# A change to a kernel

A Trainium2 kernel in raw Bass. Each change is traced through the code before it is run; then its result is given, and at the end why.

## The inputs

From the reference program:

~~~python
D_MODEL = 1024
BATCH = 1
SEQ = 1024
DEPTH = 1
POOL_WIDTH = 256
POOL_GROUPS = 4
POOL_GROUP_DIM = POOL_WIDTH // POOL_GROUPS
POOL_WINDOWS = (2, 4, 8, 16)
GDN_HEADS = 6
GDN_HEAD_DIM = 128
GDN_WIDTH = GDN_HEADS * GDN_HEAD_DIM
D_MIX = POOL_WIDTH + GDN_WIDTH
CONV_WIDTH = 4
CHUNK = 64
D_FF = -(-8 * D_MODEL // (3 * 256)) * 256
IN_COLS = POOL_WIDTH + 4 * GDN_WIDTH + 2 * GDN_HEADS
N_MOD = 6
EPS = 1e-6
kernel_name = 'hybrid_pool_gdn_adaln_block'
_drawn_inputs = setup_inputs
def setup_inputs(seed: int = 0) -> dict:
    key = jax.random.key(seed)
    ks = jax.random.split(key, 20)
    f32 = jnp.float32
    nrm = lambda k, shape, s: jax.random.normal(k, shape, f32) * s
    dt = jnp.exp(jax.random.uniform(ks[7], (DEPTH, GDN_HEADS), f32, np.log(1e-3), np.log(1e-1)))
    return {
        'x': nrm(ks[0], (BATCH, SEQ, D_MODEL), 1.0),
        'c': nrm(ks[1], (BATCH, D_MODEL), 1.0),
        'w_ada': nrm(ks[2], (DEPTH, D_MODEL, N_MOD * D_MODEL), 0.5 * D_MODEL ** -0.5),
        'b_ada': nrm(ks[3], (DEPTH, N_MOD * D_MODEL), 0.01),
        'norm_mix_gain': 1.0 + nrm(ks[4], (DEPTH, D_MODEL), 0.1),
        'w_in': nrm(ks[5], (DEPTH, D_MODEL, IN_COLS), D_MODEL ** -0.5),
        'conv_w': nrm(ks[6], (DEPTH, CONV_WIDTH, 3 * GDN_WIDTH), CONV_WIDTH ** -0.5),
        'a_log': jnp.log(jax.random.uniform(ks[8], (DEPTH, GDN_HEADS), f32, 1.0, 16.0)),
        'dt_bias': dt + jnp.log(-jnp.expm1(-dt)),
        'gdn_norm_gain': 1.0 + nrm(ks[9], (DEPTH, GDN_HEAD_DIM), 0.1),
        'w_pool': nrm(ks[10], (DEPTH, POOL_GROUPS, POOL_GROUP_DIM, POOL_GROUP_DIM), POOL_GROUP_DIM ** -0.5),
        'pool_scale': 1.0 + nrm(ks[11], (DEPTH, POOL_WIDTH), 0.1),
        'w_out': nrm(ks[12], (DEPTH, D_MIX, D_MODEL), D_MIX ** -0.5),
        'norm_ffn_gain': 1.0 + nrm(ks[13], (DEPTH, D_MODEL), 0.1),
        'w_gate_up': nrm(ks[14], (DEPTH, D_MODEL, 2 * D_FF), D_MODEL ** -0.5),
        'w_down': nrm(ks[15], (DEPTH, D_FF, D_MODEL), D_FF ** -0.5),
        'norm_final_gain': 1.0 + nrm(ks[16], (D_MODEL,), 0.1),
    }
def setup_inputs(seed=0):
    import zlib
    import numpy as np
    out = dict(_drawn_inputs(seed))
    spreads = {}
    factors = {'b_ada': 4.99, 'gdn_norm_gain': 3.075, 'pool_scale': 3.764}
    for name, (base, spread) in spreads.items():
        noise = np.random.default_rng([zlib.crc32(name.encode()), seed]).standard_normal(out[name].shape)
        drawn = base * np.exp(spread * noise) if base else spread * noise
        out[name] = __import__('jax').numpy.asarray(drawn.astype(out[name].dtype))
    for name, factor in factors.items():
        out[name] = (out[name] * factor).astype(out[name].dtype)
    return out
~~~

## The kernel

This version passes the check below. Parts that the changes do not touch are left out, as marked.

~~~python
import concourse.bass as bass
from concourse import mybir
from concourse.alu_op_type import AluOpType as ALU
from contextlib import ExitStack
F32 = mybir.dt.float32
F32R = mybir.dt.float32r
BF16 = mybir.dt.bfloat16
I16 = mybir.dt.int16
ACT = mybir.ActivationFunctionType
AX = mybir.AxisListType
P = 128
D_MODEL, SEQ = 1024, 1024
KT = D_MODEL // P
NC = SEQ // P
POOL_W, HEADS, HD = 256, 6, 128
GDN_W = HEADS * HD
# ... lines 17 to 20 left out
EPS = 1e-6
PT = POOL_W // P
QKVT = 3 * GDN_W // P
ZT = GDN_W // P
G3 = 3
GW = G3 * P
HALF = 512
LEVELS = 7
# ... lines 29 to 36 left out
KB = 1024
SBUF_BASE, SBUF_END = 16512, 212832
def settled(eng, value):
    return value if isinstance(value, int) else eng.compute_val(value)
class Chain:
    def __init__(self, eng, sem):
        self.eng, self.sem, self.n, self.dyn, self.n0 = eng, sem, 0, 0, 0
    def link(self, ins):
        self.n += 1
        ins.then_inc(self.sem, 1)
        self.eng.wait_ge(self.sem, self.n + self.dyn)
    def enter(self, trip, per):
        self.n0, self.dyn = self.n, trip * per
    def leave(self, trips, per):
        assert self.n - self.n0 == per, (self.n - self.n0, per)
        self.n, self.dyn = self.n0 + trips * per, 0
def hybrid_block(nc, x, c, w_ada, b_ada, norm_mix_gain, w_in, conv_w, a_log, dt_bias, gdn_gain,
# ... lines 54 to 68 left out
    ident = small("ident", [P])
    tri = small("tri", [P])
    below = small("below", [P])
    ones = small("ones", [P])
    lmask = small("lmask", [LEVELS, P], BF16)
# ... lines 74 to 83 left out
    NSC = 5
    S_BETA, S_G, S_EG, S_ED, S_EL = range(NSC)
    allsc = small("allsc", [NC, NSC, HEADS])
    sc = [small(f"sc{s}", [NSC, HEADS]) for s in range(2)]
    rr = [small(f"rr{s}", [2 * HEADS]) for s in range(2)]
    ssb = small("ssb", [2 * HEADS])
    nbk = small("nbk", [HEADS])
    kdec = small("kdec", [HEADS])
    rq2 = [small(f"rq2{s}", [HEADS]) for s in range(2)]
# ... lines 93 to 103 left out
    gate_m = at("gate_m", B0, [D_MODEL])
# ... lines 105 to 134 left out
    stage = [at(f"stage{s}", E0 + 12 * KB * s, [QKVT + ZT, P]) for s in range(2)]
    pos = [E0 + 24 * KB]
    def temp(name, free=(HEADS, P), dt=F32, alias=None):
        n = 4 * free[0] * free[1]
        o = pos[0] if alias is None else alias
        t = at(name, o, list(free), dt)
        if alias is None:
            pos[0] += n
        return t, o
    Tm, o_T = temp("Tm")
# ... lines 145 to 151 stand in the diff
    QD = [temp(f"QD{s}")[0] for s in range(2)]
    Kd = [temp(f"Kd{s}")[0] for s in range(2)]
    Vb = [temp(f"Vb{s}")[0] for s in range(2)]
    KbT = [temp(f"KbT{s}")[0] for s in range(2)]
    Sm, _ = temp("Sm")
    Rm, _ = temp("Rm")
    om, _ = temp("om")
    y_hi, o_yh = temp("y_hi", (KT, P), F32R)
    y_lo, o_yl = temp("y_lo", (KT, P), F32R)
    xn2, _ = temp("xn2", (KT, P), alias=o_yh)
    junk2, _ = temp("junk2", (KT, P), alias=o_yl)
    xt, _ = temp("xt", (KT, P))
# ... lines 164 to 182 left out
    with ctx:
        ps = ctx.enter_context(nc.psum_tensor("ps", [P, 8, HALF], F32))
        def sem(name):
            return ctx.enter_context(nc.semaphore(name))
        def bank2(b):
            return ps[:, b:b + 2, :].rearrange("p a n -> p (a n)")
        def grp(b):
            return ps[:, b, 0:GW]
        def grp3(b):
            return ps[:, b, 0:GW].rearrange("p (h n) -> p h n", h=G3)
        def bc(t, g):
            return t[:, G3 * g:G3 * g + G3].unsqueeze(2).to_broadcast([P, G3, P])
        def flat(t, g=None):
            v = t[:, :, :] if g is None else t[:, G3 * g:G3 * g + G3, :]
            return v.rearrange("p h n -> p (h n)")
# ... lines 198 to 206 left out
        s_const = sem("constants_ready")
# ... lines 208 to 244 left out
        s_stg = [sem(f"chunk_staged{s}") for s in range(2)]
        s_xin = sem("x_chunk_loaded")
        s_h2st = sem("h2_stored")
        (s_sq, s_ktr, s_vtr, s_ssr, s_rr, s_scc, s_vb, s_kbd, s_kdd, s_kbtr, s_kbT, s_slg, s_arg,
         s_exp, s_e, s_ti, s_kk, s_qk, s_na, s_qd, s_y, s_t, s_utr, s_u, s_xmm, s_xc) = [
            sem(n) for n in (
                "qk_squared", "k_transposed", "v_transposed", "square_sums_read", "norms_ready",
                "chunk_scalars_ready", "v_beta_ready", "k_beta_ready", "k_decay_ready",
                "kb_transposed", "kbT_ready", "decay_weights_ready", "decay_args", "decay_exp",
# ... lines 254 to 259 stand in the diff
                "state_ready", "k_state_product", "q_state_product", "rhs_ready", "o1_copied",
# ... lines 261 to 292 left out
        spill3 = qkvz_d.rearrange("t p n -> p t n")
        @block.sync
        def _(sp):
# ... lines 296 to 338 left out
            for s in range(2):
                sp.wait_ge(s_spill[s], 16 * (QKVT + ZT) // 2)
# ... lines 341 to 348 stand in the diff
            def h2_store(cc):
                sp.wait_ge(s_h2, cc + 1)
                sp.dma_start(h2_d[bass.ds(cc * P, P), :],
                             xt[:, :, :].rearrange("p k n -> p (k n)")).then_inc(s_h2st, 16)
            stage_load(0, 0)
# ... lines 354 to 364 stand in the diff
                x_load(cc)
            with sp.Fori(0, 3) as i:
# ... lines 367 to 420 left out
        def _(pool):
# ... lines 422 to 429 left out
            g.affine_select(out=tri[:, :], in_=one, compare_op=ALU.is_ge, fill=0.0, base=0,
                            pattern=[[1, P]], channel_multiplier=-1)
            g.affine_select(out=below[:, :], in_=one, compare_op=ALU.is_gt, fill=0.0, base=0,
                            pattern=[[-1, P]], channel_multiplier=1).then_inc(s_const, 1)
            ch.link(g.memset(wpb[:, :, :], 0.0))
            for lv in range(LEVELS):
# ... lines 436 to 446 stand in the diff
                for hf in range(2):
                    w = WINDOWS[2 * t + hf]
                    rows = slice(64 * hf, 64 * hf + 64)
# ... lines 450 to 453 left out
            g.memset(seqb[1][:, 0:PAD], 0.0).then_inc(s_const, 1)
# ... lines 455 to 471 left out
            ch.leave(6, 4)
            pool.wait_ge(s_pst, 1)
# ... lines 474 to 499 stand in the diff
                ch.link(g.tensor_tensor(oc[:, 1, :], oc[:, 0, :], epsh[:, :], ALU.add))
                ch.link(g.tensor_tensor(oc[:, 2, :], oc[:, 1, :], mhalf[:, 0:HEADS], ALU.pow))
                ch.link(g.tensor_tensor(oc[:, 3, :], oc[:, 2, :], rr[s][:, 0:HEADS], ALU.mult))
                for gr in range(2):
                    o = om[:, G3 * gr:G3 * gr + G3, :]
                    g.tensor_tensor(o, o, bc(oc[:, 3, :], gr), ALU.mult).then_inc(s_on, 1)
            def r_tail(cc):
# ... lines 507 to 525 stand in the diff
# ... lines 526 to 528 left out
        def _(act):
# ... lines 530 to 618 left out
            a.activation(allsc[:, :, S_ED, :], ps[:, 0, n48:2 * n48].rearrange(
                "p (c h) -> p c h", h=HEADS), ACT.Exp)
            a.activation(allsc[:, :, S_EL, :], ps[:, 0, 2 * n48:3 * n48].rearrange(
                "p (c h) -> p c h", h=HEADS), ACT.Exp).then_inc(s_ex, 1)
# ... lines 623 to 645 stand in the diff
                    a.activation(flat(Xm, gr), grp(2 * gr), ACT.Copy).then_inc(s_xc, 1)
            def r_o1(cc, guard):
                for gr in range(2):
                    act.wait_ge(s_o1, cc * 2 + (gr + 1))
                    if guard:
                        act.wait_ge(s_ylo, cc * 2)
                    a.activation(flat(om, gr), grp(5 + 2 * gr), ACT.Copy).then_inc(s_o1c, 1)
# ... lines 653 to 663 left out
            def r_yhi(cc):
                a.activation(y_hi[:, 0:PT, :], ypool[:, :, bass.ds(cc * P, P)],
                             ACT.Copy).then_inc(s_yhi, 1)
                for gr in range(2):
                    act.wait_ge(s_yf, cc * 2 + (gr + 1))
                    a.activation(y_hi[:, PT + G3 * gr:PT + G3 * gr + G3, :],
                                 om[:, G3 * gr:G3 * gr + G3, :], ACT.Copy).then_inc(s_yhi, 1)
            def r_ssx(cc):
                act.wait_ge(s_h2, cc + 1)
                a.activation(flat(junk2), flat(xt), ACT.Square,
                             accum_out=ssx2[:, 0:1]).then_inc(s_h2sq, 1)
            def r_h2n(cc):
                for h in range(2):
                    act.wait_ge(s_htr, cc * 2 + (h + 1))
# ... lines 678 to 717 stand in the diff
            r_yhi(7)
            r_ssx(7)
            r_h2n(7)
            def f_hi(k):
                act.wait_ge(s_f_hf, k + 1)
                a.activation(h2n_hi[:, k, :], h2n_f[:, k, :], ACT.Copy).then_inc(s_f_hi, 1)
# ... lines 724 to 792 left out
        def _(dve):
# ... lines 794 to 943 left out
            v.tensor_scalar(ssf[:, 0:NC], ps[:, 4, 0:NC], 1.0 / POOL_W, EPS, ALU.mult,
                            ALU.add).then_inc(s_pst, 1)
            dve.wait_ge(s_pmm, 3)
            for t in range(PT):
# ... lines 948 to 950 left out
# ... lines 951 to 999 stand in the diff
# ... lines 1000 to 1006 left out
            def r_state(cc, s):
# ... lines 1008 to 1015 left out
                for gr in range(2):
                    dve.wait_ge(s_o2, cc * 2 + (gr + 1))
                    for n in range(G3):
                        h = G3 * gr + n
                        last = v.scalar_tensor_tensor(
# ... lines 1021 to 1027 stand in the diff
                        "p h n -> p (h n)")
                    v.scalar_tensor_tensor(out=flat(om, gr), in0=grp(5 + 2 * gr),
                                           scalar=cols_b[:, CB_GG:CB_GG + 1], in1=z,
                                           op0=ALU.mult, op1=ALU.mult).then_inc(s_yf, 1)
# ... lines 1032 to 1034 left out
                for gr in range(2):
                    dve.wait_ge(s_yhi, cc * 3 + (gr + 2))
# ... lines 1037 to 1050 stand in the diff
                                ALU.add).then_inc(s_ssx2, 1)
# ... lines 1052 to 1095 stand in the diff
                v.tensor_tensor(u_lo[s][:, :, :], u_raw[s][:, :, :],
# ... lines 1097 to 1166 left out
        def _(pe):
# ... lines 1168 to 1255 left out
            for n, m in enumerate((tri, below, ones)):
                last = t_.matmul(ps[:, 0, n * n48:(n + 1) * n48], m[:, :],
                                 spt[:, 0, :, :].rearrange("p c h -> p (c h)"),
# ... lines 1259 to 1300 stand in the diff
                        last = t_.matmul(ps[:, 2 * gr, n * P:(n + 1) * P],
# ... lines 1302 to 1347 stand in the diff
                        pe.wait_ge(s_h2n, cc * 2)
                    for n in range(G3):
                        h = G3 * gr + n
# ... lines 1351 to 1357 stand in the diff
                                         Sm[:, h, :], start=True, stop=True)
# ... lines 1359 to 1364 stand in the diff
                        last = t_.matmul(ps[:, 4 + 2 * gr, n * P:(n + 1) * P], Um[s][:, h, :],
                                         Rm[:, h, :], start=True, stop=True)
                    last.then_inc(s_vmm, 1)
            def r3(cc, s):
                for gr in range(2):
                    pe.wait_ge(s_v, cc * 2 + (gr + 1))
                    for n in range(G3):
                        h = G3 * gr + n
                        last = t_.matmul(ps[:, 4 + 2 * gr, n * P:(n + 1) * P], Kd[s][:, h, :],
                                         Rm[:, h, :], start=True, stop=True)
                    last.then_inc(s_sd, 1)
                for gr in range(2):
                    pe.wait_ge(s_o1c, cc * 2 + (gr + 1))
                    for n in range(G3):
                        h = G3 * gr + n
                        last = t_.matmul(ps[:, 5 + 2 * gr, n * P:(n + 1) * P], QD[s][:, h, :],
                                         Rm[:, h, :], start=True, stop=True)
                    last.then_inc(s_o2, 1)
# ... lines 1383 to 1389 left out
            def mix(cc, k):
# ... lines 1391 to 1397 stand in the diff
                        last = t_.matmul(ps[:, 4 + 2 * b, :], y[:, k, :],
                                         w[:, k, b * HALF:(b + 1) * HALF],
                                         start=(k == 0 and n == 0),
                                         stop=(k == KT - 1 and n == 2))
                if k == KT - 1:
                    last.then_inc(s_op, 1)
            def r6(cc):
                pe.wait_ge(s_xn2, cc + 1)
                for h in range(2):
                    for n in range(4):
# ... lines 1408 to 1459 stand in the diff
            for k in range(KT):
                mix(7, k)
# ... lines 1462 to 1533 left out
~~~

## The check

Each version is built for the chip and then run in the instruction-level simulator with its race detector on. The run must end, and the outputs must be finite and agree with the reference within bounds. A version can fail by a data race, a semaphore race, a deadlock, NaN or inf, wrong values, a read of memory that it has not written, or a refusal by the build. The simulator fills memory that was never written with NaN and refuses most reads of bytes that still belong to an earlier tile. The race detector takes semaphore waits and drains, with what follows from them, as order. Queue order serves between TensorE's matmuls and transposes, except in the row-tile case below; on another engine it does not order a compute instruction's write after an earlier compute instruction's read, whatever the distance. It also counts as data races, when nothing orders them, two engines on one PSUM bank and 32-partition quadrant, reads included; two matmuls from different row tiles of one tiling mode into one bank and quadrant; and two Pool instructions in which different Q7 cores both read or both write the same 16 partitions, the cores being counted from each operand's start partition. A wait on an engine's compute instruction covers its earlier compute instructions. Most reads of SBUF or PSUM bytes last written under another tensor's name are refused, padding included.

## Change 1, to the kernel above

~~~diff
--- before.py
+++ after.py
@@ -145,7 +145,7 @@
     Xm, o_X = temp("Xm")
     slg, _ = temp("slg", alias=o_T)
     kb, _ = temp("kb", alias=o_X)
-    sqb, _ = temp("sqb", (2 * HEADS, P), alias=o_T)
+    rkt, _ = temp("rkt", alias=o_T)
     Em, _ = temp("Em")
     NA, _ = temp("NA")
     Um = [temp(f"Um{s}")[0] for s in range(2)]
@@ -254,6 +254,11 @@
                 "decay_ready", "inverse_init", "kk_products", "qk_products", "na_ready", "qd_ready",
                 "level_product", "inverse_updated", "inverse_transposed", "u_ready",
                 "level_x_product", "level_x_ready")]
+        s_stz = [sem(f"z_staged{s}") for s in range(2)]
+        s_sums0 = sem("first_square_sums")
+        s_uz = sem("inverse_first_level")
+        s_uf = sem("inverse_complete")
+        s_hm = sem("gated_mix_ready")
         (s_s, s_ks, s_o1, s_r, s_o1c, s_vmm, s_v, s_o2, s_sd, s_o, s_sso, s_on, s_otr, s_yf,
          s_yhi, s_ylo, s_op, s_h2, s_ssx2, s_rst2, s_xn2, s_htr, s_h2n) = [
             sem(n) for n in (
@@ -341,8 +346,11 @@
             sp.wait_ge(s_prs, 2)
             sp.wait_ge(s_gev, 2)
             def stage_load(cc, s):
-                sp.dma_start(stage[s][:, :, :],
-                             spill3[:, :, bass.ds(cc * P, P)]).then_inc(s_stg[s], 16)
+                sp.dma_start(stage[s][:, 0:QKVT, :],
+                             spill3[:, 0:QKVT, bass.ds(cc * P, P)]).then_inc(s_stg[s], 16)
+            def z_load(cc, s):
+                sp.dma_start(stage[s][:, QKVT:, :],
+                             spill3[:, QKVT:, bass.ds(cc * P, P)]).then_inc(s_stz[s], 16)
             def x_load(cc):
                 sp.dma_start(xt[:, :, :].rearrange("p k n -> p (k n)"),
                              x2[bass.ds(cc * P, P), :]).then_inc(s_xin, 16)
@@ -354,11 +362,15 @@
             sp.dma_start(wo_raw[:, :, :],
                          wout.rearrange("(k p) n -> p k n", p=P)).then_inc(s_wo, 16)
             stage_load(1, 1)
+            z_load(0, 0)
+            z_load(1, 1)
             x_load(0)
             def step(cc, s):
-                sp.wait_ge(s_yf, cc * 2)
                 if s is not None:
+                    sp.wait_ge(s_o1, cc * 2)
                     stage_load(cc + 1, s)
+                    sp.wait_ge(s_yf, cc * 2)
+                    z_load(cc + 1, s)
                 h2_store(cc - 1)
                 sp.wait_ge(s_h2st, cc * 16)
                 sp.wait_ge(s_xn2, cc)
@@ -436,11 +448,14 @@
                 b = 1 << lv
                 m = lmask[:, lv, :].rearrange("p (a h r) -> p a h r", h=2, r=b)
                 o = one.rearrange("p (a h r) -> p a h r", h=2, r=b)
-                ch.link(g.affine_select(out=m, in_=o, compare_op=ALU.is_ge, fill=0.0, base=-b,
-                                        pattern=[[-2 * b, P // (2 * b)], [-2 * P, 2], [0, b]],
+                tr = lv in (0, LEVELS - 1)
+                ch.link(g.affine_select(out=m, in_=o, compare_op=ALU.is_ge, fill=0.0,
+                                        base=-2 * P if tr else -b,
+                                        pattern=[[-2 * b, P // (2 * b)],
+                                                 [2 * P if tr else -2 * P, 2], [0, b]],
                                         channel_multiplier=1))
                 ch.link(g.affine_select(out=m, in_=m, compare_op=ALU.is_ge, fill=0.0,
-                                        base=2 * b - 1,
+                                        base=(b if tr else 2 * b) - 1,
                                         pattern=[[2 * b, P // (2 * b)], [0, 2], [0, b]],
                                         channel_multiplier=-1))
             for t in range(PT):
@@ -474,26 +489,36 @@
             g.tensor_tensor(ssf[:, NC:2 * NC], ssf[:, 0:NC], mhalf[:, 0:NC],
                             ALU.pow).then_inc(s_psq, 1)
             pool.wait_ge(s_scr, 1)
-            def p_part(cc, s, first):
+            def norm_root(cc, s):
                 pool.wait_ge(s_ssr, cc + 1)
                 g.tensor_tensor(rr[s][:, :], ssb[:, :], mhalf[:, :], ALU.pow).then_inc(s_rr, 1)
+            def u_init(s):
+                g.tensor_copy(Um[s][:, :, :], ident[:, :].unsqueeze(1).to_broadcast(
+                    [P, HEADS, P])).then_inc(s_ti, 1)
+            def p_slg(cc, s):
+                pool.wait_ge(s_scc, cc + 1)
+                if not (isinstance(cc, int) and cc == 0):
+                    pool.wait_ge(s_xmm, cc * (2 * LEVELS - 2))
                 for gr in range(2):
                     g.tensor_tensor(slg[:, G3 * gr:G3 * gr + G3, :],
                                     below[:, :].unsqueeze(1).to_broadcast([P, G3, P]),
                                     bc(sc[s][:, S_G, :], gr), ALU.mult).then_inc(s_slg, 1)
-                for gr in range(2):
-                    count = settled(pool, cc * 2 + (gr + 1))
-                    pool.wait_ge(s_const, 1)
-                    pool.wait_ge(s_arg, count)
-                    g.tensor_copy(Tm[:, G3 * gr:G3 * gr + G3, :],
-                                  ident[:, :].unsqueeze(1).to_broadcast([P, G3, P])
-                                  ).then_inc(s_ti, 1)
+            def p_e(cc, s):
+                for gr in range(2):
+                    pool.wait_ge(s_arg, cc * 2 + (gr + 1))
+                    last = g.tensor_tensor(rkt[:, G3 * gr:G3 * gr + G3, :],
+                                           tri[:, :].unsqueeze(1).to_broadcast([P, G3, P]),
+                                           bc(rr[s][:, HEADS:], gr), ALU.mult)
+                ch.link(last)
                 for gr in range(2):
                     e = Em[:, G3 * gr:G3 * gr + G3, :]
                     pool.wait_ge(s_exp, cc * 2 + (gr + 1))
-                    ch.link(g.tensor_tensor(e, e, tri[:, :].unsqueeze(1).to_broadcast(
-                        [P, G3, P]), ALU.mult))
-                    g.tensor_tensor(e, e, bc(rr[s][:, HEADS:], gr), ALU.mult).then_inc(s_e, 1)
+                    g.tensor_tensor(e, e, rkt[:, G3 * gr:G3 * gr + G3, :],
+                                    ALU.mult).then_inc(s_e, 1)
+            def r_h2(cc):
+                pool.wait_ge(s_hm, cc + 1)
+                pool.wait_ge(s_xin, cc * 16 + 16)
+                g.tensor_tensor(flat(xt), flat(xt), flat(xn2), ALU.add).then_inc(s_h2, 1)
             def r_part(cc, s):
                 pool.wait_ge(s_sso, cc * 2 + 2)
                 ch.link(g.tensor_tensor(oc[:, 0, :], sso[:, :], rq2[s][:, :], ALU.mult))
@@ -507,19 +532,34 @@
                 pool.wait_ge(s_ssx2, cc + 1)
                 g.tensor_tensor(rst2[:, 0:1], ssx2[:, 1:2], mhalf[:, 0:1],
                                 ALU.pow).then_inc(s_rst2, 1)
-            def body(cc, s):
-                p_part(cc, s, False)
+            def body(cc, s, first=False, last=False):
+                p_slg(cc, s)
+                if not first:
+                    r_tail(cc - 2)
+                p_e(cc, s)
                 r_part(cc - 1, 1 - s)
-                r_tail(cc - 1)
-            p_part(0, 0, True)
-            PER = 2 * (2 + 4)
-            with pool.Fori(0, 3) as i:
-                ch.enter(i, PER)
+                if not last:
+                    norm_root(cc + 1, 1 - s)
+                    u_init(1 - s)
+                r_h2(cc - 1)
+            norm_root(0, 0)
+            u_init(0)
+            u_init(1)
+            p_slg(0, 0)
+            p_e(0, 0)
+            norm_root(1, 1)
+            PER = 2 * (1 + 4)
+            body(1, 1, first=True)
+            body(2, 0)
+            with pool.Fori(1, 3) as i:
+                ch.enter(i - 1, PER)
                 body(i * 2 + 1, 1)
                 body(i * 2 + 2, 0)
-            ch.leave(3, PER)
-            body(7, 1)
+            ch.leave(2, PER)
+            body(7, 1, last=True)
+            r_tail(6)
             r_part(7, 1)
+            r_h2(7)
             r_tail(7)
             for t in range(NC):
                 pool.wait_ge(s_fss, t + 1)
@@ -623,23 +663,26 @@
             def squares(cc, s, dma):
                 act.wait_ge(s_stg[s], dma)
                 if cc is not None:
-                    act.wait_ge(s_u, cc * (2 * LEVELS))
-                a.activation(flat(sqb), stage[s][:, 0:2 * HEADS, :].rearrange(
+                    act.wait_ge(s_qd, cc * 2)
+                    if not (isinstance(cc, int) and cc == 1):
+                        act.wait_ge(s_o2, cc * 2 - 2)
+                a.activation(flat(Em), stage[s][:, HEADS:2 * HEADS, :].rearrange(
+                    "p h n -> p (h n)"), ACT.Square)
+                a.activation(flat(Rm), stage[s][:, 0:HEADS, :].rearrange(
                     "p h n -> p (h n)"), ACT.Square).then_inc(s_sq, 1)
             def p_kbT(cc, s):
                 for gr in range(2):
                     act.wait_ge(s_kbtr, cc * 2 + (gr + 1))
-                    a.activation(flat(KbT[s], gr), grp(2 * gr), ACT.Copy).then_inc(s_kbT, 1)
-            def p_exp(cc, guard):
+                    a.activation(flat(KbT[s], gr), grp(2 * gr + 1), ACT.Copy).then_inc(s_kbT, 1)
+            def p_exp(cc):
                 for gr in range(2):
                     act.wait_ge(s_arg, cc * 2 + (gr + 1))
-                    if guard:
-                        act.wait_ge(s_qd, cc * 2)
-                    a.activation(flat(Em, gr), grp(2 * gr + 1), ACT.Exp).then_inc(s_exp, 1)
+                    a.activation(flat(Em, gr), grp(5 + 2 * gr), ACT.Exp).then_inc(s_exp, 1)
             def level_u(cc, s, lv):
-                for gr in range(2):
-                    act.wait_ge(s_utr, cc * (2 * LEVELS) + (2 * lv + gr + 1))
-                    a.activation(flat(Um[s], gr), grp(2 * gr), ACT.Copy).then_inc(s_u, 1)
+                dst = Tm if lv == 0 else Um[s]
+                for gr in range(2):
+                    act.wait_ge(s_utr, cc * (2 * LEVELS - 2) + (2 * lv + gr + 1))
+                    a.activation(flat(dst, gr), grp(2 * gr), ACT.Copy).then_inc(s_u, 1)
             def level_x(cc, lv):
                 for gr in range(2):
                     act.wait_ge(s_xmm, cc * (2 * LEVELS - 2) + (2 * (lv - 1) + gr + 1))
@@ -678,40 +721,54 @@
                     a.activation(h2n_f[:, 4 * h:4 * h + 4, bass.ds(cc * P, P)],
                                  ps[:, 4 + 2 * h, :].rearrange("p (k n) -> p k n", k=4),
                                  ACT.Copy).then_inc(s_h2n, 1)
-            def body(cc, s, dma):
-                squares(cc, s, dma)
-                r_o1(cc - 1, not (isinstance(cc, int) and cc == 1))
+            def body(cc, s, dma, first=False):
+                if not first:
+                    r_ssx(cc - 2)
+                p_exp(cc)
                 p_kbT(cc, s)
-                p_exp(cc, True)
+                if not first:
+                    r_h2n(cc - 2)
+                level_u(cc, s, 0)
+                r_o1(cc - 1, not first)
+                level_x(cc, 1)
                 r_v(cc - 1)
-                level_u(cc, s, 0)
+                level_u(cc, s, 1)
+                level_x(cc, 2)
+                level_u(cc, s, 2)
                 r_sso(cc - 1)
-                for lv in range(1, LEVELS):
+                level_x(cc, 3)
+                r_yhi(cc - 1)
+                level_u(cc, s, 3)
+                if dma is not None:
+                    squares(cc + 1, 1 - s, dma)
+                for lv in range(4, LEVELS):
                     level_x(cc, lv)
-                    level_u(cc, s, lv)
-                    if lv == 2:
-                        r_yhi(cc - 1)
-                r_ssx(cc - 1)
-                r_h2n(cc - 1)
+                    if lv < LEVELS - 1:
+                        level_u(cc, s, lv)
             def wo_hi_copy(k):
                 a.activation(wo_hi[:, k, :], wo_raw[:, k, :], ACT.Copy).then_inc(s_wohi, 1)
             squares(None, 0, 16)
+            p_exp(0)
             p_kbT(0, 0)
-            p_exp(0, False)
             level_u(0, 0, 0)
             act.wait_ge(s_wo, 16)
             for lv in range(1, LEVELS):
                 level_x(0, lv)
                 for k in ((0, 1) if lv == 1 else (lv,)):
                     wo_hi_copy(k)
-                level_u(0, 0, lv)
+                if lv < LEVELS - 1:
+                    level_u(0, 0, lv)
+                if lv == 3:
+                    squares(1, 1, 16)
             wo_hi_copy(KT - 1)
-            body(1, 1, 16)
+            body(1, 1, 32, True)
             body(2, 0, 32)
             with act.Fori(1, 3) as i:
-                body(i * 2 + 1, 1, i * 16 + 16)
+                body(i * 2 + 1, 1, i * 16 + 32)
                 body(i * 2 + 2, 0, i * 16 + 32)
-            body(7, 1, 64)
+            body(7, 1, None)
+            r_ssx(6)
+            r_h2n(6)
             r_o1(7, True)
             r_v(7)
             r_sso(7)
@@ -951,49 +1008,68 @@
                 last.then_inc(s_prs, 1)
             dve.wait_ge(s_ex, 1)
             v.memset(Sm[:, :, :], 0.0).then_inc(s_scr, 1)
-            def p_head(cc, s):
-                dve.wait_ge(s_vtr, cc * 2 + 2)
+            def square_sums():
+                v.tensor_scalar(ssb[:, :], ps[:, 3, GW:GW + 2 * HEADS], EPS, None,
+                                ALU.add).then_inc(s_ssr, 1)
+            def scalars(cc, s):
+                rk = rr[s][:, HEADS:2 * HEADS]
+                rq = rr[s][:, 0:HEADS]
                 ch.link(v.tensor_copy(sc[s][:, :, :], allsc[:, bass.ds(cc, 1), :, :].rearrange(
                     "p a b h -> p (a b) h")))
-                v.tensor_scalar(ssb[:, :], ps[:, 3, GW:GW + 2 * HEADS], EPS, None,
-                                ALU.add).then_inc(s_ssr, 1)
-                for gr in range(2):
+                dve.wait_ge(s_rr, cc + 1)
+                v.scalar_tensor_tensor(out=nbk[:, :], in0=rk, scalar=-1.0,
+                                       in1=sc[s][:, S_BETA, :], op0=ALU.mult, op1=ALU.mult)
+                ch.link(v.tensor_tensor(kdec[:, :], rk, sc[s][:, S_ED, :], ALU.mult))
+                v.scalar_tensor_tensor(out=rq2[s][:, :], in0=rq,
+                                       scalar=1.0 / HD, in1=rq, op0=ALU.mult,
+                                       op1=ALU.mult).then_inc(s_scc, 1)
+            def p_k(cc, s):
+                for gr in range(2):
+                    dve.wait_ge(s_ktr, cc * 2 + (gr + 1))
+                    v.tensor_tensor(kb[:, G3 * gr:G3 * gr + G3, :], grp3(2 * gr), bc(nbk, gr),
+                                    ALU.mult).then_inc(s_kbd, 1)
+                for gr in range(2):
+                    v.tensor_tensor(Kd[s][:, G3 * gr:G3 * gr + G3, :], grp3(2 * gr),
+                                    bc(kdec, gr), ALU.mult).then_inc(s_kdd, 1)
+            def p_vb(cc, s):
+                for gr in range(2):
+                    dve.wait_ge(s_vtr, cc * 2 + (gr + 1))
                     v.tensor_tensor(Vb[s][:, G3 * gr:G3 * gr + G3, :], grp3(2 * gr + 1),
                                     bc(sc[s][:, S_BETA, :], gr), ALU.mult).then_inc(s_vb, 1)
-            def p_k(cc, s):
-                dve.wait_ge(s_rr, cc + 1)
-                rk = rr[s][:, HEADS:2 * HEADS]
-                rq = rr[s][:, 0:HEADS]
-                v.scalar_tensor_tensor(out=nbk[:, :], in0=rk, scalar=-1.0,
-                                       in1=sc[s][:, S_BETA, :], op0=ALU.mult, op1=ALU.mult)
-                v.scalar_tensor_tensor(out=rq2[s][:, :], in0=rq,
-                                       scalar=1.0 / HD, in1=rq, op0=ALU.mult, op1=ALU.mult)
-                ch.link(v.tensor_tensor(kdec[:, :], rk, sc[s][:, S_ED, :], ALU.mult))
-                for gr in range(2):
-                    v.tensor_tensor(kb[:, G3 * gr:G3 * gr + G3, :], grp3(2 * gr), bc(nbk, gr),
-                                    ALU.mult)
-                    v.tensor_tensor(Kd[s][:, G3 * gr:G3 * gr + G3, :], grp3(2 * gr),
-                                    bc(kdec, gr), ALU.mult).then_inc(s_kdd, 1)
             def p_na(cc, s):
                 for gr in range(2):
+                    dve.wait_ge(s_qk, cc * 2 + (gr + 1))
+                    dve.wait_ge(s_e, cc * 2 + (gr + 1))
+                    v.tensor_tensor(flat(QD[s], gr), grp(5 + 2 * gr), flat(Em, gr),
+                                    ALU.mult).then_inc(s_qd, 1)
+                for gr in range(2):
                     dve.wait_ge(s_kk, cc * 2 + (gr + 1))
-                    dve.wait_ge(s_e, cc * 2 + (gr + 1))
+                    dve.wait_ge(s_ti, cc + 1)
                     v.tensor_tensor(flat(NA, gr), grp(2 * gr), flat(Em, gr),
                                     ALU.mult).then_inc(s_na, 1)
-                for gr in range(2):
-                    dve.wait_ge(s_qk, cc * 2 + (gr + 1))
-                    v.tensor_tensor(flat(QD[s], gr), grp(2 * gr + 1), flat(Em, gr),
-                                    ALU.mult).then_inc(s_qd, 1)
-            def level_t(cc, lv):
-                for gr in range(2):
-                    count = settled(dve, cc * (2 * LEVELS) + (2 * lv + gr + 1))
+            def masked(dst, gr, lv, src):
+                h = slice(G3 * gr, G3 * gr + G3)
+                return v.copy_predicated(dst[:, h, :],
+                                         lmask[:, lv, :].bitcast(I16).unsqueeze(1).to_broadcast(
+                                             [P, G3, P]), src)
+            def level_u0(cc, s):
+                for gr in range(2):
+                    count = settled(dve, cc * 2 + (gr + 1))
+                    dve.wait_ge(s_const, 2)
+                    dve.wait_ge(s_na, count)
+                    masked(Um[s], gr, 0, NA[:, G3 * gr:G3 * gr + G3, :]).then_inc(s_uz, 1)
+            def level_t(cc, s, lv, sums=False):
+                for gr in range(2):
+                    if sums and gr == 1:
+                        dve.wait_ge(s_y, cc * (2 * LEVELS - 2) + (2 * lv))
+                        square_sums()
+                    count = settled(dve, cc * (2 * LEVELS - 2) + (2 * lv + gr - 1))
                     dve.wait_ge(s_const, 2)
                     dve.wait_ge(s_y, count)
-                    if lv == 0:
-                        dve.wait_ge(s_ti, cc * 2 + (gr + 1))
-                    v.copy_predicated(Tm[:, G3 * gr:G3 * gr + G3, :],
-                                      lmask[:, lv, :].bitcast(I16).unsqueeze(1).to_broadcast(
-                                          [P, G3, P]), grp3(2 * gr + 1)).then_inc(s_t, 1)
+                    if lv < LEVELS - 1:
+                        masked(Tm, gr, lv, grp3(2 * gr + 1)).then_inc(s_t, 1)
+                    else:
+                        masked(Um[s], gr, lv, grp3(2 * gr + 1)).then_inc(s_uf, 1)
             def r_rhs(cc, s):
                 for gr in range(2):
                     dve.wait_ge(s_ks, cc * 2 + (gr + 1))
@@ -1021,7 +1097,8 @@
                             out=om[:, h, :], in0=om[:, h, :], scalar=sc[s][:, S_EG, h:h + 1],
                             in1=ps[:, 5 + 2 * gr, n * P:(n + 1) * P], op0=ALU.mult, op1=ALU.add)
                     last.then_inc(s_o, 1)
-            def r_y(cc, s):
+            def r_y(cc, s, z_dma):
+                dve.wait_ge(s_stz[s], z_dma)
                 for gr in range(2):
                     dve.wait_ge(s_otr, cc * 2 + (gr + 1))
                     z = stage[s][:, QKVT + G3 * gr:QKVT + G3 * gr + G3, :].rearrange(
@@ -1037,14 +1114,12 @@
                     r = slice(PT + G3 * gr, PT + G3 * gr + G3)
                     v.tensor_tensor(y_lo[:, r, :], om[:, G3 * gr:G3 * gr + G3, :],
                                     y_hi[:, r, :].bitcast(F32), ALU.subtract).then_inc(s_ylo, 1)
-            def r_h2(cc):
+            def r_hm(cc):
                 dve.wait_ge(s_op, cc + 1)
-                x_ = flat(xt)
                 t_ = flat(xn2)
                 v.tensor_tensor(t_[:, 0:HALF], ps[:, 4, :], gate_m[:, 0:HALF], ALU.mult)
-                ch.link(v.tensor_tensor(t_[:, HALF:], ps[:, 6, :], gate_m[:, HALF:], ALU.mult))
-                dve.wait_ge(s_xin, cc * 16 + 16)
-                v.tensor_tensor(x_, x_, t_, ALU.add).then_inc(s_h2, 1)
+                v.tensor_tensor(t_[:, HALF:], ps[:, 6, :], gate_m[:, HALF:],
+                                ALU.mult).then_inc(s_hm, 1)
             def r_xn(cc):
                 dve.wait_ge(s_h2sq, cc + 1)
                 v.tensor_scalar(ssx2[:, 1:2], ssx2[:, 0:1], 1.0 / D_MODEL, EPS, ALU.mult,
@@ -1052,44 +1127,57 @@
                 dve.wait_ge(s_rst2, cc + 1)
                 v.tensor_scalar(flat(xn2), flat(xt), rst2[:, 0:1], None,
                                 ALU.mult).then_inc(s_xn2, 1)
-            def body(cc, s):
-                p_head(cc, s)
+            def body(cc, s, z_dma, first=False, last=False):
+                p_k(cc, s)
+                if not first:
+                    r_xn(cc - 2)
+                p_na(cc, s)
+                level_u0(cc, s)
+                p_vb(cc, s)
                 r_rhs(cc - 1, 1 - s)
-                p_k(cc, s)
-                p_na(cc, s)
+                level_t(cc, s, 1)
                 r_state(cc - 1, 1 - s)
-                level_t(cc, 0)
-                level_t(cc, 1)
-                level_t(cc, 2)
-                r_y(cc - 1, 1 - s)
-                for lv in range(3, 7):
-                    level_t(cc, lv)
-                r_h2(cc - 1)
-                r_xn(cc - 1)
+                level_t(cc, s, 2)
+                r_y(cc - 1, 1 - s, z_dma)
+                level_t(cc, s, 3)
+                level_t(cc, s, 4, not last)
+                level_t(cc, s, 5)
+                if not last:
+                    scalars(cc + 1, 1 - s)
+                r_hm(cc - 1)
+                level_t(cc, s, 6)
             def wo_lo_sub(k):
                 dve.wait_ge(s_wohi, k + 1)
                 v.tensor_tensor(wo_lo[:, k, :], wo_raw[:, k, :], wo_hi[:, k, :].bitcast(F32),
                                 ALU.subtract).then_inc(s_wosp, 1)
-            p_head(0, 0)
+            dve.wait_ge(s_sums0, 1)
+            square_sums()
+            scalars(0, 0)
             p_k(0, 0)
             p_na(0, 0)
-            level_t(0, 0)
+            level_u0(0, 0)
+            p_vb(0, 0)
             for lv in range(1, LEVELS):
-                level_t(0, lv)
+                level_t(0, 0, lv, lv == 4)
+                if lv == 5:
+                    scalars(1, 1)
                 wo_lo_sub(lv - 1)
             wo_lo_sub(KT - 2)
             wo_lo_sub(KT - 1)
-            PER = 2 * 3
-            with dve.Fori(0, 3) as i:
-                ch.enter(i, PER)
-                body(i * 2 + 1, 1)
-                body(i * 2 + 2, 0)
-            ch.leave(3, PER)
-            body(7, 1)
+            PER = 2 * 2
+            body(1, 1, 16, first=True)
+            body(2, 0, 16)
+            with dve.Fori(1, 3) as i:
+                ch.enter(i - 1, PER)
+                body(i * 2 + 1, 1, i * 16 + 16)
+                body(i * 2 + 2, 0, i * 16 + 16)
+            ch.leave(2, PER)
+            body(7, 1, 64, last=True)
+            r_xn(6)
             r_rhs(7, 1)
             r_state(7, 1)
-            r_y(7, 1)
-            r_h2(7)
+            r_y(7, 1, 64)
+            r_hm(7)
             r_xn(7)
             def u_lo_sub(s, n):
                 dve.wait_ge(s_uhi, n)
@@ -1259,42 +1347,47 @@
                                  start=True, stop=True)
             last.then_inc(s_gmx, 1)
             pe.wait_ge(s_scr, 1)
-            def p_tr(cc, s, dma):
-                pe.wait_ge(s_stg[s], dma)
+            def square_sums(s, cc):
+                pe.wait_ge(s_sq, cc + 1)
+                for h in range(2 * HEADS):
+                    src = Rm if h < HEADS else Em
+                    last = t_.matmul(ps[:, 3, GW + h:GW + h + 1], src[:, h % HEADS, :],
+                                     ones[:, 0:1], start=True, stop=True)
+                return last
+            def p_arg(cc):
+                for gr in range(2):
+                    pe.wait_ge(s_slg, cc * 2 + (gr + 1))
+                    for n in range(G3):
+                        last = t_.matmul(ps[:, 5 + 2 * gr, n * P:(n + 1) * P],
+                                         slg[:, G3 * gr + n, :], tri[:, :], start=True, stop=True)
+                    last.then_inc(s_arg, 1)
+            def p_ktr(cc, s):
                 for gr in range(2):
                     if not (isinstance(cc, int) and cc == 0):
-                        pe.wait_ge(s_u, cc * (2 * LEVELS) + (gr - 1))
+                        pe.wait_ge(s_xc, cc * (2 * LEVELS - 2) + (gr - 1))
                     for n in range(G3):
                         last = t_.transpose(ps[:, 2 * gr, n * P:(n + 1) * P],
                                             stage[s][:, HEADS + G3 * gr + n, :], ident[:, :])
                     last.then_inc(s_ktr, 1)
-                for gr in range(2):
-                    if gr == 1:
-                        pe.wait_ge(s_sq, cc + 1)
-                        for h in range(2 * HEADS):
-                            t_.matmul(ps[:, 3, GW + h:GW + h + 1], sqb[:, h, :], ones[:, 0:1],
-                                      start=True, stop=True)
+            def p_qk(cc, s):
+                for gr in range(2):
+                    pe.wait_ge(s_exp, cc * 2 + (gr + 1))
+                    for n in range(G3):
+                        h = G3 * gr + n
+                        last = t_.matmul(ps[:, 5 + 2 * gr, n * P:(n + 1) * P],
+                                         stage[s][:, HEADS + h, :], stage[s][:, h, :],
+                                         start=True, stop=True)
+                    last.then_inc(s_qk, 1)
+            def p_kb(cc):
+                for gr in range(2):
+                    pe.wait_ge(s_kbd, cc * 2 + (gr + 1))
                     for n in range(G3):
                         last = t_.transpose(ps[:, 2 * gr + 1, n * P:(n + 1) * P],
-                                            stage[s][:, 2 * HEADS + G3 * gr + n, :], ident[:, :])
-                    last.then_inc(s_vtr, 1)
-            def p_kb(cc):
-                for gr in range(2):
-                    pe.wait_ge(s_kdd, cc * 2 + (gr + 1))
-                    for n in range(G3):
-                        last = t_.transpose(ps[:, 2 * gr, n * P:(n + 1) * P],
                                             kb[:, G3 * gr + n, :], ident[:, :])
                     last.then_inc(s_kbtr, 1)
-            def p_arg(cc):
-                for gr in range(2):
-                    pe.wait_ge(s_slg, cc * 2 + (gr + 1))
-                    pe.wait_ge(s_vb, cc * 2 + (gr + 1))
-                    for n in range(G3):
-                        last = t_.matmul(ps[:, 2 * gr + 1, n * P:(n + 1) * P],
-                                         slg[:, G3 * gr + n, :], tri[:, :], start=True, stop=True)
-                    last.then_inc(s_arg, 1)
             def p_kk(cc, s):
                 for gr in range(2):
+                    pe.wait_ge(s_kdd, cc * 2 + (gr + 1))
                     pe.wait_ge(s_kbT, cc * 2 + (gr + 1))
                     for n in range(G3):
                         h = G3 * gr + n
@@ -1302,46 +1395,50 @@
                                          stage[s][:, HEADS + h, :], KbT[s][:, h, :],
                                          start=True, stop=True)
                     last.then_inc(s_kk, 1)
-                for gr in range(2):
-                    pe.wait_ge(s_exp, cc * 2 + (gr + 1))
-                    for n in range(G3):
-                        h = G3 * gr + n
-                        last = t_.matmul(ps[:, 2 * gr + 1, n * P:(n + 1) * P],
-                                         stage[s][:, HEADS + h, :], stage[s][:, h, :],
-                                         start=True, stop=True)
-                    last.then_inc(s_qk, 1)
-            def level_y0(cc):
-                for gr in range(2):
-                    pe.wait_ge(s_na, cc * 2 + (gr + 1))
-                    pe.wait_ge(s_qd, cc * 2 + (gr + 1))
+            def p_vtr(cc, s):
+                for gr in range(2):
                     for n in range(G3):
                         last = t_.transpose(ps[:, 2 * gr + 1, n * P:(n + 1) * P],
-                                            NA[:, G3 * gr + n, :], ident[:, :])
-                    last.then_inc(s_y, 1)
+                                            stage[s][:, 2 * HEADS + G3 * gr + n, :], ident[:, :])
+                    last.then_inc(s_vtr, 1)
+            def level_0(cc, s):
+                for gr in range(2):
+                    pe.wait_ge(s_uz, cc * 2 + (gr + 1))
+                    for n in range(G3):
+                        last = t_.transpose(ps[:, 2 * gr, n * P:(n + 1) * P],
+                                            Um[s][:, G3 * gr + n, :], ident[:, :])
+                    last.then_inc(s_utr, 1)
             def level_x(cc, lv):
                 for gr in range(2):
-                    pe.wait_ge(s_u, cc * (2 * LEVELS) + (2 * (lv - 1) + gr + 1))
+                    pe.wait_ge(s_u, cc * (2 * LEVELS - 2) + (2 * (lv - 1) + gr + 1))
                     for n in range(G3):
                         h = G3 * gr + n
                         last = t_.matmul(ps[:, 2 * gr, n * P:(n + 1) * P], NA[:, h, :],
                                          Tm[:, h, :], start=True, stop=True)
                     last.then_inc(s_xmm, 1)
-            def level_y(cc, s, lv):
-                for gr in range(2):
+            def level_y(cc, s, lv, sums=False):
+                for gr in range(2):
+                    if sums and gr == 1:
+                        square_sums(1 - s, cc + 1)
                     pe.wait_ge(s_xc, cc * (2 * LEVELS - 2) + (2 * (lv - 1) + gr + 1))
+                    if lv == 1:
+                        pe.wait_ge(s_vb, cc * 2 + (gr + 1))
                     for n in range(G3):
                         h = G3 * gr + n
-                        last = t_.matmul(ps[:, 2 * gr + 1, n * P:(n + 1) * P], Um[s][:, h, :],
-                                         Xm[:, h, :], start=True, stop=True)
+                        u_, x_ = Um[s][:, h, :], Xm[:, h, :]
+                        if lv == LEVELS - 1:
+                            u_, x_ = x_, u_
+                        last = t_.matmul(ps[:, 2 * gr + 1, n * P:(n + 1) * P], u_, x_,
+                                         start=True, stop=True)
                     last.then_inc(s_y, 1)
             def level_tr(cc, lv):
                 for gr in range(2):
-                    pe.wait_ge(s_t, cc * (2 * LEVELS) + (2 * lv + gr + 1))
+                    pe.wait_ge(s_t, cc * (2 * LEVELS - 4) + (2 * (lv - 1) + gr + 1))
                     for n in range(G3):
                         last = t_.transpose(ps[:, 2 * gr, n * P:(n + 1) * P],
                                             Tm[:, G3 * gr + n, :], ident[:, :])
                     last.then_inc(s_utr, 1)
-            def r1(cc, s, first):
+            def r1_ks(cc, s, first):
                 for gr in range(2):
                     if not first:
                         pe.wait_ge(s_s, cc * 2 + (gr - 1))
@@ -1351,7 +1448,10 @@
                         last = t_.matmul(ps[:, 4 + 2 * gr, n * P:(n + 1) * P], KbT[s][:, h, :],
                                          Sm[:, h, :], start=True, stop=True)
                     last.then_inc(s_ks, 1)
-                for gr in range(2):
+            def r1_o1(cc, s, last_chunk=False):
+                for gr in range(2):
+                    if not last_chunk:
+                        pe.wait_ge(s_qd, cc * 2 + (gr + 3))
                     for n in range(G3):
                         h = G3 * gr + n
                         last = t_.matmul(ps[:, 5 + 2 * gr, n * P:(n + 1) * P], stage[s][:, h, :],
@@ -1359,6 +1459,7 @@
                     last.then_inc(s_o1, 1)
             def r2(cc, s):
                 for gr in range(2):
+                    pe.wait_ge(s_uf, cc * 2 + (gr + 1))
                     pe.wait_ge(s_r, cc * 2 + (gr + 1))
                     for n in range(G3):
                         h = G3 * gr + n
@@ -1391,7 +1492,7 @@
                 if k == 0:
                     pe.wait_ge(s_ylo, cc * 2 + 2)
                     pe.wait_ge(s_s, cc * 2 + 2)
-                if mix.first:
+                if cc is mix.first:
                     pe.wait_ge(s_wosp, k + 1)
                 for n, (y, w) in enumerate(((y_lo, wo_hi), (y_hi, wo_lo), (y_hi, wo_hi))):
                     for b in range(2):
@@ -1408,52 +1509,64 @@
                         last = t_.transpose(ps[:, 4 + 2 * h, n * P:(n + 1) * P],
                                             xn2[:, 4 * h + n, :], ident[:, :])
                     last.then_inc(s_htr, 1)
-            def body(cc, s, dma, first):
-                mix.first = first
-                p_tr(cc, s, dma)
-                r1(cc - 1, 1 - s, first)
+            def body(cc, s, first=False, last=False):
+                p_arg(cc)
+                p_ktr(cc, s)
+                p_qk(cc, s)
                 p_kb(cc)
-                p_arg(cc)
+                p_kk(cc, s)
+                p_vtr(cc, s)
+                if not first:
+                    r6(cc - 2)
+                r1_ks(cc - 1, 1 - s, first)
+                level_0(cc, s)
+                r1_o1(cc - 1, 1 - s)
+                level_x(cc, 1)
                 r2(cc - 1, 1 - s)
-                p_kk(cc, s)
-                r3(cc - 1, 1 - s)
-                level_y0(cc)
-                level_tr(cc, 0)
-                level_x(cc, 1)
                 level_y(cc, s, 1)
                 level_tr(cc, 1)
+                r3(cc - 1, 1 - s)
                 level_x(cc, 2)
                 level_y(cc, s, 2)
                 level_tr(cc, 2)
                 r4(cc - 1)
-                for lv in range(3, LEVELS):
+                level_x(cc, 3)
+                level_y(cc, s, 3)
+                mix(cc - 1, 0)
+                level_tr(cc, 3)
+                mix(cc - 1, 1)
+                for lv in (4, 5):
                     level_x(cc, lv)
-                    if lv < 6:
-                        mix(cc - 1, 3 * (lv - 3))
-                    level_y(cc, s, lv)
-                    if lv < 6:
-                        mix(cc - 1, 3 * (lv - 3) + 1)
+                    mix(cc - 1, 3 * lv - 10)
+                    level_y(cc, s, lv, lv == 4 and not last)
+                    mix(cc - 1, 3 * lv - 9)
                     level_tr(cc, lv)
-                    if lv < 5:
-                        mix(cc - 1, 3 * (lv - 3) + 2)
-                r6(cc - 1)
-            p_tr(0, 0, 16)
+                    mix(cc - 1, 3 * lv - 8)
+                level_x(cc, 6)
+                level_y(cc, s, 6)
+            mix.first = 0
+            square_sums(0, 0).then_inc(s_sums0, 1)
+            p_arg(0)
+            p_ktr(0, 0)
+            p_qk(0, 0)
             p_kb(0)
-            p_arg(0)
             p_kk(0, 0)
-            level_y0(0)
-            level_tr(0, 0)
+            p_vtr(0, 0)
+            level_0(0, 0)
             for lv in range(1, LEVELS):
                 level_x(0, lv)
-                level_y(0, 0, lv)
-                level_tr(0, lv)
-            body(1, 1, 16, True)
-            body(2, 0, 32, False)
+                level_y(0, 0, lv, lv == 4)
+                if lv < LEVELS - 1:
+                    level_tr(0, lv)
+            body(1, 1, first=True)
+            body(2, 0)
             with pe.Fori(1, 3) as i:
-                body(i * 2 + 1, 1, i * 16 + 16, False)
-                body(i * 2 + 2, 0, i * 16 + 32, False)
-            body(7, 1, 64, False)
-            r1(7, 1, False)
+                body(i * 2 + 1, 1)
+                body(i * 2 + 2, 0)
+            body(7, 1, last=True)
+            r6(6)
+            r1_ks(7, 1, False)
+            r1_o1(7, 1, True)
             r2(7, 1)
             r3(7, 1)
             r4(7)
~~~

### Trace

1. Hunks in order.
 - `sqb` goes; `rkt` (6x128 fp32) aliases `o_T`, beside `Tm` and `slg`.
 - Six semaphores are added: `s_stz` (2), `s_sums0`, `s_uz`, `s_uf`, `s_hm`.
 - SP: stage load is split into qkv (`s_stg`) and z (`s_stz`); the qkv reload waits on `s_o1`.
 - Pool: `lmask` levels 0 and 6 are transposed; `norm_root`, `u_init`, `p_slg`, `p_e`, `r_h2` are new; order and PER change.
 - ACT: squares go to `Em` and `Rm`; KbT is read from banks 1/3, Exp from 5/7; level 0 goes to `Tm`; `r_ssx`/`r_h2n` move a chunk later.
 - DVE: `scalars`, `p_vb`, `level_u0`, `level_t` ending in `Um`, `r_hm`.
 - PE: matching reorder, operand swap at level 6, `square_sums` into bank 3 at level 4.

2. Masks. The old conditions give p >= b+2ba and p < 2b(a+1) on h=0. The new ones, `base=-2*P`, step `2*P` on h, give p-256-2ba+256h >= 0, so h=1 and p >= 2ba, with p < 2ba+b. That is the exact transpose. Level 0 now masks untransposed `NA` into `Um`=ident, and `Tm` is its transpose. At level 6 `u_, x_ = x_, u_` gives Xm^T Um, the transpose of the old product, masked by the transposed mask into `Um`. The algebra agrees.

3. Counters. Per chunk: `s_utr` 2+10=12, `s_u` 12 (levels 0 to 5), `s_xmm` 12, `s_y` 12, `s_t` 10. `level_t` waits 12cc+2lv+gr-1: level 1 gr 0 gives 1, level 6 gr 1 gives 12. `level_tr` waits 10cc+2(lv-1)+gr+1. All fit. Pool links per body: 1 in `p_e`, 4 in `r_part`, so PER 10. DVE links: 2 in `scalars`, so PER 4. Both loops run i=1,2 with `enter(i - 1, ...)` and `leave(2, PER)`.

4. DMA counts. ACT `body(1,1,32)` squares chunk 2 in slot 0 (second load, 32). Body(3) squares chunk 4 at 48; body(6), i=2, chunk 7 slot 1 at 64. z: body(1) needs 16, body(3) chunk 2 needs 32, body(7) chunk 6 needs 64. All match. The PE wait on `s_stg` is gone; `square_sums` waits `s_sq`, which ACT raises after waiting `s_stg`, before any PE read of that slot.

5. Can the early qkv reload overrun a reader? In step(cc) slot s last held chunk cc-1; its last reader is `r1_o1(cc-1)`, which raises `s_o1` to 2cc. ACT's squares and the PE transposes precede it. z still waits `s_yf` 2cc. Closed.

6. `o_T` names. `slg` is written after `s_xmm` 12cc, so `Tm`'s last read is over. `rkt` group gr is written after `s_arg`, the end of PE's read of `slg`. `rkt` is read before `s_e`; `Tm` is written by ACT after `s_utr`, behind `s_uz`, behind `p_na`, which waited `s_e` for both groups. `Tm` is wholly written before any masked copy. The removed `s_const` wait on `ident` is covered by `ch.link(g.memset(wpb...` on Pool.

7. `Em` and `Rm`. `squares` waits `s_qd`, yet `NA` reads `Em` after QD. Does that race? ACT's earlier `level_u(cc, s, 0)` waits `s_utr`, which follows `s_uz` and hence the NA products. Closed. `Rm`: `s_o2` 2cc ends r3(cc-1). Next writers: `p_exp` waits `s_arg`, `r_rhs` waits `s_ks`, both raised by PE after its `square_sums`. The dropped guard on `p_exp` is thereby replaced.

8. Banks 1/3 and 0/2. `p_ktr` writes 0/2 after `s_xc` of level 6. `p_kb` writes 1/3 after `s_kbd`, later on DVE than level 6's reads. `p_kk` overwrites 0/2 after `s_kdd`; `p_vtr` follows `s_kbT`; `level_y` 1 waits `s_vb`. In bank 3 the sums go in after level 3's reads (`s_t`), gr 1's product follows, and DVE reads after `s_y` 12cc+8. PE's next bank 3 write stands behind level 4's `s_t`, raised after `square_sums` on DVE. The Trainium skill says `first_mm` clears bits over the bank, not data, so gr 1's start leaves the sums.

9. Banks 5/7. arg, exp, qk (`s_exp`), QD, o1 (`s_qd` 2cc+gr+1), copy, o2 (`s_o1c`), then the output transposes and `r_y`. The next `p_arg` follows `mix`, which waited `s_ylo`, past `r_y`. For `r1_o1(7, 1, True)` the missing wait is met by `s_ylo`, which `mix` waited earlier. First use in chunk 0 follows `s_scr`, raised by DVE after its pool reads and `s_ex`. Banks 4/6: r6(cc-2) needs `s_xn2`, behind `s_hm`; `r1_ks` waits `s_h2n`.

10. `u_init(1-s)` against r2(cc-1): it comes after `r_part(cc-1)`, whose `s_sso` follows o2, hence r2. `s_ti` is 2 at first, 3 after body(1), 8 after body(6); the need is cc+1. `scalars(cc+1)` overwrites `sc`, `rq2` read for cc-1: DVE waited `s_otr`, behind Pool's `s_on`. The DVE-on-DVE read/write pair also gets its wait there.

11. `xn2`/`y_hi`, `junk2`/`y_lo`. `r_hm` writes `xn2` after `s_op`; Pool reads it after `s_hm`; `r_xn` rewrites after `s_h2sq`, behind `s_h2`. ACT `r_yhi(cc-1)` comes after `r_h2n(cc-2)`, which waited both `s_htr`. Pool's new add has only SBUF operands, which is legal.

12. Deadlock, body(3): Pool p_slg(3) has `s_scc` 4 from DVE body(2); ACT r_ssx(1) has `s_h2` 2 from Pool body(2); DVE r_xn(1) then gets `s_rst2` from r_tail(1), which stands before p_e. SP step(2) finishes on `s_xn2` 2, step(3) on `s_o1` 6 loads chunk 4, and ACT squares(4) proceeds. r4 waits Pool r_part(2) after p_e(3), which has its inputs. r_yhi before level_u 3 needs r_y, which precedes level_t 3. mix k runs 0,1,2-4,5-7; r_hm follows. No cycle. At the end r_xn(6) frees x_load(7), then r_h2(7).

13. Left out: the output buffer of `r_sso`, the earlier tenants of `Rm` and `Um[1]`, and the total semaphore count. No printed line shows a fault there. `mix.first` is 0 and `cc is mix.first` holds only in body(1).

14. Every traced hazard closes. The riskiest new access is ACT's square into `Em` while DVE's `NA` product may read it; the `act.wait_ge(s_utr, ...)` of `level_u` 0 closes it. The forecast is a pass, with residual risk in early writes to regions whose former users are not printed.

Verdict before the run: it passes the check (chance of passing: 77 in 100).

### Result

The version passed the check.

## Why change 1 passed

A near version failed with a data race:

~~~text
PsumBankConflict: PSUM bank conflict (core 0): Activation READ(ps) and the earlier DVE READ(ps) both use PSUM bank 0, partitions 0-31, and nothing orders them: the earlier instruction is DVE instruction #178 and engine Activation is only synchronized with DVE instructions through #176.
Prior Instruction I-2574 : DVE TensorTensor out=[dt.float32@Kd0_140_set:[[768, 128], [1, 384]]] in=[dt.float32@ps_set:[[4096, 128], [1, 384]], dt.float32@kdec_71_set:[[6, 128], [1, 3], [0, 128]]] op=AluOpType.mult  update:S[k_decay_ready]++1
[cut]
~~~

From that version to this one:

~~~diff
--- before.py
+++ after.py
@@ -674,5 +674,5 @@
                 for gr in range(2):
                     act.wait_ge(s_kbtr, cc * 2 + (gr + 1))
-                    a.activation(flat(KbT[s], gr), grp(2 * gr), ACT.Copy).then_inc(s_kbT, 1)
+                    a.activation(flat(KbT[s], gr), grp(2 * gr + 1), ACT.Copy).then_inc(s_kbT, 1)
             def p_exp(cc):
                 for gr in range(2):
~~~

The place that could most easily break is the `KbT` copy. In `p_k`, DVE reads `grp3(2 * gr)`, banks 0 and 2, once for `kb` and again for `Kd`. PE's `p_kb` waits only on `s_kbd`, which the `kb` products raise, so ACT, released by `s_kbtr`, may run while the `Kd` products still read banks 0 and 2.

`a.activation(flat(KbT[s], gr), grp(2 * gr + 1), ACT.Copy)` reads banks 1 and 3, where `p_kb` put the transposes, so the overlap meets no shared bank. PE's later writes are held: `p_kk` waits for `s_kdd` and `s_kbT`, and `p_vtr` follows those waits.

The near version differs only in that line, reading `grp(2 * gr)`. Its message names the ACT read of bank 0 against the `Kd0` product, DVE #178, with ACT synchronized through #176; by the code #176 is likely the first `kb` product, the one that `s_kbd` reports. It would also have copied un-scaled k transposes instead of `kb` (not run to values).

The rule is two engines on one PSUM bank and quadrant, reads included. It comes from the message and the check, and the Trainium skill's PSUM page agrees: a ScalarE read against a VectorE read collides on trn2.

The trace in hindsight. The forecast was right. Step 8 came nearest to deciding it, with `p_kb` writing banks 1/3 after `s_kbd` and `p_kk` held by `s_kdd`; step 1 noted that KbT is read from banks 1/3. Neither set ACT's `KbT` read against the `Kd` reads still running on banks 0/2, the pair that the near version broke, and step 14 called the `Em` square the riskiest access instead. The output transposes in step 9 and the `r4` wait in step 12 rest on left-out lines. The pass settles, for the simulator, step 13's doubts on the `r_sso` buffer, the earlier tenants of `Rm` and `Um[1]`, and the semaphore count.

To carry over. When a reorder lets a consumer start on an earlier semaphore (here `s_kbd` instead of `s_kdd`), list the producer engine's later reads that this semaphore does not cover, and check that the released engine touches none of their PSUM banks, reads against reads included.
